# A change to a kernel

A Trainium2 kernel in Tile. Each change is traced through the code before it is run; then its result is given, and at the end why.

## The inputs

From the reference program:

~~~python
D_MODEL = 1024
BATCH = 1
SEQ = 1024
DEPTH = 1
CHUNK = 64
LEFT_CHUNKS = 8
BAND = (LEFT_CHUNKS + 1) * CHUNK
ATT_HEADS = 8
ATT_HEAD_DIM = 64
ATT_WIDTH = ATT_HEADS * ATT_HEAD_DIM
MAX_REL_DIST = 128
SGU_CHUNK = 128
SGU_GROUPS = 4
SGU_WIDTH = 512
SGU_GROUP_DIM = SGU_WIDTH // SGU_GROUPS
N_BRANCHES = 2
IN_WIDTH = 3 * ATT_WIDTH + 2 * SGU_WIDTH + N_BRANCHES * D_MODEL
D_FF = -(-(8 * D_MODEL) // (3 * 256)) * 256
EPS = 1e-6
kernel_name = "hybrid_chunk_attn_sgu_block"
_first_inputs = setup_inputs
_narrow_inputs = setup_inputs
~~~

The reference program's inputs, by name, type and shape:

~~~text
x: float32 [1, 1024, 1024]
norm_mix: float32 [1, 1024]
w_in: float32 [1, 1024, 4608]
att_rel_bias: float32 [1, 8, 257]
sgu_norm_gain: float32 [1, 512]
sgu_norm_bias: float32 [1, 512]
sgu_w: float32 [1, 4, 128, 128]
sgu_b: float32 [1, 4, 128]
w_br_att: float32 [1, 512, 1024]
w_br_sgu: float32 [1, 512, 1024]
b_gate: float32 [1, 2, 1024]
w_out: float32 [1, 1024, 1024]
norm_ffn: float32 [1, 1024]
w_ffn_in: float32 [1, 1024, 5632]
w_ffn_out: float32 [1, 2816, 1024]
norm_final: float32 [1024]
~~~

## The kernel

This version passes the check below. Parts that the changes do not touch are left out, as marked.

~~~python
from contextlib import ExitStack
from itertools import chain
import numpy as np
import concourse.bass as bass
import concourse.tile as tile
from concourse import mybir
from concourse._compat import with_exitstack
from concourse.masks import make_identity
F32 = mybir.dt.float32
F32R = mybir.dt.float32r
AF = mybir.ActivationFunctionType
OP = mybir.AluOpType
P = 128
D = 1024
S = 1024
KB = D // P
HALF = 512
NT = S // P
HEADS = 8
DH = 64
PAIRS = HEADS // 2
BANDT = 5
GROUPS = 4
DFF = 2816
FB = DFF // P
PARTS = 3
LAST = FB - 6 * PARTS
TAKE_F = (0, 2, 1, 2, 0, 2, 3, 2, 2, 4, 2, 1)
TAKE_G = (0, 2, 1, 1, 1, 3, 2, 2, 2, 2, 2, 1, 1, 1, 1, 1, 1, 2, 1, 1, 2, 0, 3)
EARLY = (0, 0, 0, 2, 2, 0, 0)
POOL_LO = (0, 2, 6)
SUMS = (0, 0, 1, 2, 2, 2, 0, 1, 3, 3, 1, 0, 1, 0, 0, 0, 0, 0, 0, 0)
LAZY = (0, 0, 1, 1, 1, 1, 1, 1, 1, 1, 1, 1, 1, 1, 1, 1, 1, 1, 1, 1)
TAKE = (2, 2, 1, 1, 1, 1, 1, 1, 1, 1, 1, 1, 1, 1, 1, 1, 1, 1, 1, 1)
LOW_G = ((0, 1, 1, 1, 0, 1, 0, 1, 1, 1, 0, 1, 0, 1, 1, 1, 0, 1, 0, 1, 1), (1, 0, 0, 0, 0, 1, 1, 0, 1, 0, 0, 1, 0, 0, 1, 0, 1, 1, 0, 0, 1))
SHARES = (((4, 5), (4, 4)), ((4, 3), (4, 4)), ((4, 3), (6, 4)), ((4, 4), (3, 3)))
WAKE = 18
SUM_AT, SPREAD_AT = 12, 8
EPS = 1e-6
NEG = -1e30
GELU_A = 0.044715
GELU_C = 0.7978845608028654
@with_exitstack
def encoder_block(ctx: ExitStack, tc: tile.TileContext, xT, w_in, w_v, w_vs, w_att, w_sgu, w_out,
                  w_ffn_in, w_ffn_out, rel, sgu_wT, sgu_rows, sgu_b, vecs, out):
    nc = tc.nc
    PSUM = bass.MemoryType.PSUM
    const = ctx.enter_context(tc.tile_pool(name="const", bufs=1))
    slots = ctx.enter_context(tc.tile_pool(name="slots", bufs=36))
    wpool = ctx.enter_context(tc.tile_pool(name="wpool", bufs=2))
    tmps = ctx.enter_context(tc.tile_pool(name="tmps", bufs=4))
    small = ctx.enter_context(tc.tile_pool(name="small", bufs=4))
    dram = ctx.enter_context(tc.tile_pool(name="dram", bufs=1, space=bass.MemoryType.DRAM))
    mixer = ctx.enter_context(ExitStack())
    more = mixer.enter_context(tc.tile_pool(name="more", bufs=4))
    ps_d = ctx.enter_context(tc.tile_pool(name="ps_d", bufs=2, space=PSUM))
    banks = ctx.enter_context(ExitStack())
    ps_w = banks.enter_context(tc.tile_pool(name="ps_w", bufs=1, space=PSUM))
    ctx.enter_context(tc.manual_schedule())
    def slot(name, shape=(P, S), dt=F32, pool=slots):
        return pool.tile(list(shape), dt, name=name, tag="slot")
    def tmp(name):
        return tmps.tile([P, HALF], F32, name=name, tag="tmp")
    halves = (slice(0, HALF), slice(HALF, S))
    psum = {"wide": ps_w, "dense": [(ps_d, "dense", 2)], "n": 0}
    def dense_ps(name):
        pools = psum["dense"]
        psum["n"] += 1
        pool, tag, bufs = pools[psum["n"] % len(pools)]
        return pool.tile([P, HALF], F32, name=name, tag=tag, bufs=bufs)
    def wide_ps(name, tag, shape=(P, S)):
        if psum["wide"] is None:
            return dense_ps(name)
        return psum["wide"].tile(list(shape), F32, name=name, tag=tag, bufs=1 + (tag == "v"))
    units = []
    def block(name, src, cols, keep=None, lo_engine=None):
        units.append(dict(name=name, src=src, cols=cols, keep=keep, lo_engine=lo_engine))
        return units[-1]
    state = {"dma": 0, "split": 0, "current": None, "due": None}
    def two_slots(name, pool=slots):
        return [slot(f"{name}_{part}", dt=F32R, pool=pool) for part in ("hi", "lo")]
    def hi_lo_slot(name):
        t = slot(name, (P, 2, HALF), F32R)
        return t[:, 0], t[:, 1]
    def weight_parts(name, pool=wpool):
        return [pool.tile([P, D], F32R, name=f"{name}_{part}", tag=part) for part in ("hi", "lo")]
    def dma_to(n):
        while state["dma"] < min(n, len(units)):
            u = units[state["dma"]]
            u["raw"] = wpool.tile([P, u["cols"]], F32, name=u["name"] + "_raw", tag="raw")
            nc.sync.dma_start(u["raw"], u["src"])
            state["dma"] += 1
# ... lines 93 to 105 left out
    def split_to(n):
        while state["split"] < min(n, len(units)):
            drain(state["current"] or split_unit(D))
    def split_some():
        if state["current"] is None and state["split"] < min(state["due"], len(units)):
            state["current"] = split_unit(HALF)
        if state["current"] is not None:
            next(state["current"], 0)
    def split_soon(n):
        if state["due"] is None:
            split_to(n)
        else:
            state["due"] = n
    def begin(u):
        n = units.index(u)
        split_to(n + 1)
        dma_to(n + 3)
        split_soon(n + 2)
    def split(dst, src, lo_engine=None):
        hi, lo = dst
        nc.scalar.copy(hi, src)
        (lo_engine or nc.gpsimd).tensor_tensor(out=lo, in0=src, in1=hi.bitcast(F32), op=OP.subtract)
    def passes(u, k, rhs):
        hi, lo = rhs
        wh, wl = u["hi"][:, k * P:(k + 1) * P], u["lo"][:, k * P:(k + 1) * P]
        return ((wh, hi), (wh, lo), (wl, hi))
    def half_unit(u, rhs, s, ps):
        kc = len(rhs)
        for k in range(kc):
            for i, (w, x) in enumerate(passes(u, k, rhs[k])):
                nc.tensor.matmul(ps, w, x[:, s], start=k == 0 and i == 0, stop=k == kc - 1 and i == 2)
                yield
    def put_low(low):
        engine, lo, src, hi = low.pop(0)
        engine.tensor_tensor(out=lo, in0=src, in1=hi, op=OP.subtract)
    def multiply(ps, weights, blocks, first):
        wh, wl = weights
        last = len(blocks) - 1
        for k, (hi, lo) in enumerate(blocks):
            ws = slice(k * P, (k + 1) * P)
            for n, (w, x) in enumerate(((wh, hi), (wh, lo), (wl, hi))):
                nc.tensor.matmul(ps, w[:, ws], x, start=first and k == 0 and n == 0, stop=k == last and n == 2,
                                 skip_group_check=True)
    pending = []
    def late_ops(keep, n=None):
        while len(pending) > keep and n != 0:
            if next(pending[0], 0) == 0:
                pending.pop(0)
            elif n is not None:
                n -= 1
    def dense(u, rhs, evac):
        begin(u)
        for half in range(2):
            ps = dense_ps(f"{u['name']}_{half}")
            s = slice(half * HALF, (half + 1) * HALF)
            late_ops(1)
            yield from half_unit(u, rhs, s, ps)
            if half:
                split_soon(units.index(u) + 3)
            ops = evac(half, s, ps)
            if ops is not None:
                pending.append(ops)
    def take(gen, n):
        for _ in range(n):
            if next(gen, 0) == 0:
                return
    def drain(*gens):
        for g in gens:
            for _ in g:
                pass
# ... lines 176 to 191 left out
    vec = const.tile([P, 40], F32, name="vec")
    nc.sync.dma_start(vec, vecs)
    g_mix, g_ffn, g_fin, b_gate = vec[:, 0:8], vec[:, 8:16], vec[:, 16:24], vec[:, 24:40]
    ident = const.tile([P, P], F32, name="ident")
    make_identity(nc, ident)
    ones = const.tile([P, 1], F32, name="ones")
    nc.gpsimd.memset(ones, 1.0)
    minus_half = const.tile([P, NT], F32, name="minus_half")
    nc.gpsimd.memset(minus_half, -0.5)
    def inverse_rms(name, ss, n):
        a = small.tile([P, n], F32, name=name + "_a", tag="rms_a")
        y = small.tile([P, n], F32, name=name + "_y", tag="rms_y")
        t = small.tile([P, n], F32, name=name + "_t", tag="rms_t")
        nc.vector.tensor_scalar(a, ss, 1.0 / D, EPS, op0=OP.mult, op1=OP.add)
        return newton(y, a, t)
    def newton(y, a, t):
        nc.gpsimd.tensor_tensor(out=y, in0=a, in1=minus_half[:, :a.shape[1]], op=OP.pow)
        nc.vector.scalar_tensor_tensor(t, y, -0.5, y, op0=OP.mult, op1=OP.mult)
        nc.vector.tensor_tensor(out=t, in0=t, in1=a, op=OP.mult)
        nc.vector.scalar_tensor_tensor(y, t, 1.5, y, op0=OP.add, op1=OP.mult)
        return y
    def sum_features(name, acc, n, tag="v"):
        ps = wide_ps(name, tag, (P, HALF if tag == "v" else S))
        for i in range(n):
            nc.tensor.matmul(ps[:, i:i + 1], acc[:, i * P:(i + 1) * P], ones, start=True, stop=True)
        return ps[:, :n]
    def spread(cols, ps, n):
        for i in range(n):
            nc.tensor.transpose(ps[:, i * P:(i + 1) * P], cols[:, i:i + 1].to_broadcast([P, P]), ident)
    xg = []
    acc = slot("acc")
    def load_x(k, parts=1):
        x.append(slot(f"x{k}"))
        xg.append((slot(f"xh{k}", dt=F32R), slot(f"xl{k}", dt=F32R)))
        for s in halves if parts == 2 else (slice(0, S),):
            nc.sync.dma_start(x[k][:, s], xT[k * P:(k + 1) * P, s])
            yield 1
            hi, lo = (part[:, s] for part in xg[k])
            nc.scalar.activation(hi, x[k][:, s], AF.Copy, scale=g_mix[:, k:k + 1])
            nc.vector.scalar_tensor_tensor(lo, x[k][:, s], g_mix[:, k:k + 1], hi.bitcast(F32),
                                           op0=OP.mult, op1=OP.subtract)
    def square_x(k):
        q = acc if k == 0 else slot(f"xq{k}")
        if k in POOL_SQUARES:
            nc.gpsimd.tensor_tensor(out=q, in0=x[k], in1=x[k], op=OP.mult)
        else:
            nc.scalar.activation(q, x[k], AF.Square)
        if k:
            nc.vector.tensor_tensor(out=acc, in0=acc, in1=q, op=OP.add)
    def load_first(c0, c1):
        s = slice(c0 * P, c1 * P)
        for u in (qw[0], kw[0]):
            if c0 == 0:
                for part in ("raw", "hi", "lo"):
                    u[part] = wpool.tile([P, D], F32 if part == "raw" else F32R, name=u["name"] + part, tag=part)
            nc.sync.dma_start(u["raw"][:, s], u["src"][:, s])
        yield 1
        for u in (qw[0], kw[0]):
            hi, lo, raw = (u[part][:, s] for part in ("hi", "lo", "raw"))
            nc.scalar.copy(hi, raw)
            nc.gpsimd.tensor_tensor(out=lo, in0=raw, in1=hi.bitcast(F32), op=OP.subtract)
    awake = wide_ps("awake", "s")[:, :P]
    warm = small.tile([P, 1], F32, name="warm", tag="warm", bufs=1)
    nc.scalar.activation(warm, ones, AF.Square)
    POOL_SQUARES = (2, 3)
# ... lines 257 to 274 left out
    for _ in range(WAKE):
# ... lines 276 to 283 left out
    def project(ps, pieces, t):
        for k in range(KB):
            u, i = pieces[k // 2], k % 2
            wh, wl = (u[part][:, i * HALF:(i + 1) * HALF] for part in ("hi", "lo"))
            hi, lo = (x[:, t * P:(t + 1) * P] for x in xg[k])
            for n, (a, b) in enumerate(((hi, wh), (hi, wl), (lo, wh))):
                nc.tensor.matmul(ps, a, b, start=k == 0 and n == 0, stop=k == KB - 1 and n == 2)
                yield
# ... lines 292 to 295 left out
    rstd_tok = const.tile([P, NT], F32, name="rstd_tok")
    def head_operands(j):
        return {n: slot(f"{n}{j}", dt=F32R) for n in ("qa", "qb", "ka", "kb", "kl")}
    def q_evac(o):
        def evac(half, s, ps):
            t = tmp("qt")
            nc.vector.scalar_tensor_tensor(t, ps, DH ** -0.5, rstd[:, s], op0=OP.mult, op1=OP.mult)
            yield 1
            nc.scalar.copy(o["qa"][:DH, s], t[:DH])
            yield 1
            nc.scalar.copy(o["qb"][DH:, s], t[DH:])
            yield 1
            nc.gpsimd.tensor_tensor(out=o["qa"][DH:, s], in0=t[:DH], in1=o["qa"][:DH, s].bitcast(F32), op=OP.subtract)
            nc.gpsimd.tensor_tensor(out=o["qb"][:DH, s], in0=t[DH:], in1=o["qb"][DH:, s].bitcast(F32), op=OP.subtract)
        return evac
# ... lines 311 to 355 left out
    def load_bias(h):
        b = apool.tile([P, band], F32, name=f"bias{h}", tag="bias", bufs=3)
        nc.sync.dma_start(b[:, 3 * P:], rel[h])
        biases[h] = b
    def fill_bias(h):
        b = biases[h]
        nc.scalar.copy(b[:, :3 * P], b[:, 3 * P:3 * P + 1].to_broadcast([P, 3 * P]))
        nc.gpsimd.memset(b[DH:, :64], NEG)
        nc.gpsimd.memset(b[:DH, band - 64:], NEG)
    steps = [(2 * j + n, (t + 4 * n) % NT) for j in range(PAIRS) for t in range(NT) for n in range(2)]
    live = {}
    def scores(i):
# ... lines 368 to 373 left out
        parts = 2 if nb == BANDT else 1
# ... lines 375 to 381 left out
        p = apool.tile([P, band], F32, name=f"p{i}", tag="p")
        low, tot, inv = (small.tile([P, 1], F32, name=f"{n}{i}", tag=n) for n in ("low", "tot", "inv"))
# ... lines 384 to 389 left out
    def exponents(i):
        e = live[i]
        nc.scalar.activation(e["p"], e["p"], AF.Exp, bias=e["low"], scale=-1.0, accum_out=e["tot"])
        nc.vector.reciprocal(e["inv"], e["tot"])
        nc.vector.tensor_scalar(e["p"], e["p"], e["inv"], None, op0=OP.mult)
    pairs = {}
    def turn(i):
# ... lines 397 to 402 left out
        if t % 2 == 0:
            pairs[h] = apool.tile([P, 2, band], F32R, name=f"pth{i}", tag="pth")
        hi = pairs[h][:, t % 2]
        lo = apool.tile([P, band], F32R, name=f"ptl{i}", tag="ptl")
# ... lines 407 to 413 left out
        hi, lo = e["pt"]
# ... lines 415 to 443 left out
    def put_values(i):
        h, t = steps[i]
        if t % 2 == 0:
            return
        ps = outs.pop(h)
        r = slice((h % 2) * DH, (h % 2) * DH + DH)
        dst = att[h // 2][r, (t - 1) * P:(t + 1) * P]
        low = apool.tile([P, 2 * P], F32, name=f"low{i}", tag="low", bufs=1)[:DH]
        nc.scalar.copy(low, ps[DH:])
        nc.vector.tensor_tensor(out=dst, in0=ps[:DH], in1=low, op=OP.add)
    def project_pair(j):
        qk[j] = head_operands(j)
        yield from dense(qw[j], xg, q_evac(qk[j]))
        yield from dense(kw[j], xg, k_evac(qk[j]))
    def gelu_ops(x):
        a = tmp("gelu")
        def cubic():
            nc.scalar.activation(a, x, AF.Square)
            yield 1
            nc.vector.tensor_scalar(a, a, GELU_A, 1.0, op0=OP.mult, op1=OP.add)
            yield 1
            nc.gpsimd.tensor_tensor(out=a, in0=a, in1=x, op=OP.mult)
            yield 1
            yield 1
        def rest(dst):
            nc.scalar.activation(a, a, AF.Tanh, scale=GELU_C)
            yield 1
            nc.vector.scalar_tensor_tensor(dst, a, 1.0, x, op0=OP.add, op1=OP.mult)
            yield 1
        return cubic, rest
    gu = []
    def project_u(g):
        def evac(half, s, ps):
            if half == 0:
                gu.append(slot(f"gu{g}", pool=more if g < 2 else slots))
            x = tmp("ux")
            nc.vector.tensor_tensor(out=x, in0=ps, in1=rstd[:, s], op=OP.mult)
            yield 1
            cubic, rest = gelu_ops(x)
            yield from cubic()
            yield from rest(gu[g][:, s])
        yield from dense(uw[g], xg, evac)
    early = {}
    def early_gate(b):
        def evac(half, s, ps):
            if half == 0:
                early[b] = slot(f"early{b}", pool=more if b else slots)
            nc.vector.tensor_tensor(out=early[b][:, s], in0=ps, in1=rstd[:, s], op=OP.mult)
            if b:
                gate_of_first(b, s)
        return evac
    def gate_of_first(b, s):
        gate = early[b][:, s]
        nc.scalar.activation(gate, gate, AF.Sigmoid, bias=b_gate[:, KB * b:KB * b + 1])
    with tc.tile_pool(name="apool", bufs=2) as apool:
# ... lines 499 to 542 left out
    late = mixer.enter_context(tc.tile_pool(name="late", bufs=6))
    psum.update(dense=[(ps_d, "dense", 2)] * 2 + [(ps_w, "v", 2)] * 2, n=-1)
    vh = []
    rows = slot("rows", (P, 2, HALF))
# ... lines 547 to 550 left out
    def gate_values():
# ... lines 552 to 556 left out
        agg = small.tile([P, NT, 2], F32, name="agg", tag="agg", bufs=1)
        scale = small.tile([P, NT], F32, name="lnr", tag="lnr", bufs=1)
        rest = {}
        def gelu_end(t):
            y = vh[t // 2][:, t % 2]
            drain(rest.pop(t)(y))
            stats = small.tile([P, 6], F32, name=f"stats{t}", tag="stats")
            nc.vector.bn_stats(stats, y)
            nc.vector.bn_aggr(agg[:, t], stats)
        def deviations(t0, n):
            a, s = (small.tile([P, n], F32, name=f"ln{x}{t0}", tag=f"ln{x}") for x in "as")
            r = scale[:, t0:t0 + n]
            nc.vector.tensor_scalar(a, agg[:, t0:t0 + n, 1], 0.25, EPS, op0=OP.mult, op1=OP.add)
            newton(r, a, s)
            nc.vector.tensor_scalar(r, r, 0.5, None, op0=OP.mult)
        def normalize(t):
            y = vh[t // 2][:, t % 2]
            nc.vector.scalar_tensor_tensor(y, y, agg[:, t, 0:1], rows[:, 0], op0=OP.subtract, op1=OP.mult)
            nc.vector.scalar_tensor_tensor(y, y, scale[:, t:t + 1], rows[:, 1], op0=OP.mult, op1=OP.add)
# ... lines 576 to 602 left out
    def mix_positions(g):
        pair = sgu[g] = two_slots(f"sgu{g}")
        mp = wide_ps(f"mix{g}", "st"[g % 2], (P, NT, P))
        for t in range(NT):
            nc.tensor.matmul(mp[:, t], vh[t // 2][:, t % 2, g * P:(g + 1) * P], mix[:, 0, g], start=True, stop=True)
        for half in range(2):
            s = slice(half * HALF, (half + 1) * HALF)
            m = tmp("mixed")
            nc.vector.tensor_tensor(out=m.rearrange("p (n t) -> p n t", n=4), in0=mp[:, 4 * half:4 * half + 4],
                                    in1=mix[:, 1, g][:, None, :].to_broadcast([P, 4, P]), op=OP.add)
            nc.vector.scalar_tensor_tensor(m, m, 0.5, gu[g][:, s], op0=OP.mult, op1=OP.mult)
            split([d[:, s] for d in pair], m)
    branch = {(b, half): [] for b in range(2) for half in range(2)}
    def of_branch(b, half, j):
        return branch[b, half][j // 2][:, j % 2]
    first_half = [None] * KB
    def split_merged(js):
        for j in js:
            if first_half[j - j % 2] is None:
                tiles = [slot(f"merged{part}{j}", (P, 2, HALF), F32R) for part in ("hi", "lo")]
                for n in range(2):
                    first_half[j - j % 2 + n] = [t[:, n] for t in tiles]
            nc.scalar.copy(first_half[j][0], of_branch(0, 0, j))
        yield 1
        for j in js:
            hi, lo = first_half[j]
            nc.vector.tensor_tensor(out=lo, in0=of_branch(0, 0, j), in1=hi.bitcast(F32), op=OP.subtract)
    def branch_evac(b, j):
        def evac(half, s, ps):
            if j % 2 == 0:
                branch[b, half].append(slot(f"br{b}_{half}_{j}", (P, 2, HALF)))
            dst = of_branch(b, half, j)
            if j:
                nc.scalar.copy(dst, ps)
            else:
                nc.vector.tensor_tensor(out=dst, in0=ps, in1=early[b][:, s], op=OP.mult)
                if b:
                    sum_ = of_branch(0, half, 0)
                    nc.gpsimd.tensor_tensor(out=sum_, in0=sum_, in1=dst, op=OP.add)
        return evac
    right_m, xn, low_m = {}, [], []
    def at(k, half):
        return xn[k][half] if k == KB - 1 else xn[k][:, halves[half]]
    def put_m(name, k, src, tiles, n, engine=nc.vector):
        hi, lo = (t[:, n] for t in tiles)
        right_m.setdefault(name, []).append((hi, lo))
        nc.scalar.copy(hi, src)
        low_m.append((engine, lo, src, hi.bitcast(F32)))
        if len(low_m) > 1:
            put_low(low_m)
    def minus(dst, a, b):
        nc.vector.tensor_tensor(out=dst, in0=a, in1=b, op=OP.subtract)
    def gate_operands():
        raw, tiles = [], None
# ... lines 657 to 659 left out
        def norm(k, s):
            last = k == KB - 1
            dst = tmp("xn7")[:, :] if last and s == halves[1] else raw[k][:, s]
            nc.vector.scalar_tensor_tensor(dst, raw[k][:, s], g_mix[:, k:k + 1], rstd[:, s], op0=OP.mult, op1=OP.mult)
            return dst
# ... lines 665 to 721 left out
        for n, _ in enumerate(dense(bw[0, j], attT, branch_evac(0, j))):
# ... lines 723 to 732 left out
    ps_f = ctx.enter_context(tc.tile_pool(name="ps_f", bufs=6, space=PSUM))
# ... lines 734 to 741 left out
    def load_gate(b, j, half=None):
        if j < KB:
            src = w_in[12 + KB * b + j]
            if b:
                raws_m[b, j, half] = places[:, half]
                nc.sync.dma_start(raws_m[b, j, half], src[:, halves[half]])
            else:
                t = wpool.tile([P, D], F32, name=f"wg{b}_{j}", tag="raw")
                nc.sync.dma_start(t, src)
                raws_m[b, j, 0], raws_m[b, j, 1] = (t[:, s] for s in halves)
    def prepare_m(n):
        while state_m["next"] < min(n, len(order_m)):
# ... lines 754 to 757 left out
            a11, a12, a21, a22 = (raws_m.get((b, j, half)) for b in range(2) for half in range(2))
            def combine(dst, op, x, y):
                nc.vector.tensor_tensor(out=dst, in0=x, in1=y, op=op)
                return dst
            if p == "6":
                live_m[j]["s3"] = combine(late.tile([P, HALF], F32, name=f"s3_{j}", tag="s3", bufs=1), OP.subtract, a11, a21)
# ... lines 764 to 776 left out
    def product_m(i):
        p, j = order_m[i]
        e = live_m[j]
        name, first = (f"p{p}", True) if p in "12" else bank_of[p]
        if first:
            e[name] = dense_ps(f"m{name}_{j}")
        multiply(e[name], [x[:, i % 2 * HALF:(i % 2 + 1) * HALF] for x in parts_m[i // 2]], right_m[moving[p]], first)
    def collect_m(i):
        p, j = order_m[i]
        e = live_m[j]
        def gate(b, x, src):
            nc.scalar.activation(x, src, AF.Sigmoid, bias=b_gate[:, KB * b + j:KB * b + j + 1])
        def op(engine, out, x, y, op):
            engine.tensor_tensor(out=out, in0=x, in1=y, op=op)
        vector, pool = nc.vector, nc.gpsimd if j < KB - 1 else nc.vector
        def whole():
            js = {2: (0, 1), 3: (2, 3), 5: (4, 5), 6: (6,), 7: (7,)}.get(j, ())
            if js:
                yield 1
                yield from split_merged(js)
                for n in js:
                    yield 1
                    dst = of_branch(0, int(n > 3), n % 4)
                    pool.tensor_tensor(out=dst, in0=of_branch(0, 1, n), in1=dst, op=OP.subtract)
        if p == "1":
            e["s"] = of_branch(1, j - 1, 0) if j < 3 else late.tile([P, HALF], F32, name=f"p1_{j}", tag="p1", bufs=1)
# ... lines 803 to 842 left out
        for n, _ in enumerate(dense(bw[1, j], sgu, branch_evac(1, j))):
# ... lines 844 to 855 left out
    def load_w(j):
        pool = wpool if j in (0, 2) else fpool if j in (4, 6) else None
        raws_w[j] = slot(f"wo{j}") if pool is None else pool.tile([P, D], F32, name=f"wo{j}", tag="raw")
        nc.sync.dma_start(raws_w[j], w_out[j])
    def combine_w(r):
        (a11, a12), (a21, a22) = ([raws_w[2 * r + row][:, s] for s in halves] for row in range(2))
        kept_w[r] = slot(f"wo_s{r}", (P, 2, HALF))
        s1, s4 = (kept_w[r][:, n] for n in range(2))
        minus_w[r] = combine(f"wo_s3_{r}", OP.subtract, a11, a21)
        yield 1
        nc.vector.tensor_tensor(out=s1, in0=a21, in1=a22, op=OP.add)
        yield 1
        minus(a11, s1, a11)
        yield 1
        minus(s4, a12, a11)
        yield 1
# ... lines 872 to 887 left out
    def operands_w():
        low, tiles = [], {}
        def put_w(name, k, src):
            if k % 2 == 0:
                tiles[name] = [slot(f"{name}w{x}{k}", (P, 2, HALF), F32R) for x in "hl"]
            hi, lo = (t[:, k % 2] for t in tiles[name])
            right_w.setdefault(name, []).append((hi, lo))
            nc.scalar.copy(hi, src)
            low.append((nc.gpsimd if k == 2 and name != "t2" else nc.vector, lo, src, hi.bitcast(F32)))
            if len(low) > 1:
                put_low(low)
        def m(half, k):
            return of_branch(0, half, k)
        for k in range(4):
            t2 = late.tile([P, HALF], F32, name=f"t2_{k}", tag="s3", bufs=1) if k == 0 else tmp(f"t2_{k}")
# ... lines 903 to 913 left out
    for i, (p, j) in enumerate(order_m):
# ... lines 915 to 923 left out
        for g in pending[:]:
            if next(g, 0) == 0:
                pending.remove(g)
        g = collect_m(i)
        if next(g, 0):
            pending.append(g)
        take(ending, (4, 3, 3, 3, 2, 2)[i] if i < 6 else 0)
    while pending:
        for g in pending[:]:
            if next(g, 0) == 0:
                pending.remove(g)
    mixer.close()
    ffn = ctx.enter_context(ExitStack())
    fpool = ffn.enter_context(tc.tile_pool(name="fpool", bufs=2))
    def ftmp(name):
        return fpool.tile([P, HALF], F32, name=name, tag="ftmp", bufs=6)
    h = []
    h_dram = dram.tile([KB, P, S], F32, name="h_dram")
    act_dram = dram.tile([FB, P, S], F32, name="act_dram")
    def add_squares(acc, x, first, engine):
        if first:
            nc.scalar.activation(acc, x, AF.Square)
            return
        q = tmp("sq")[:, :x.shape[1]]
        nc.scalar.activation(q, x, AF.Square)
        engine.tensor_tensor(out=acc, in0=acc, in1=q, op=OP.add)
    def residual(j):
        if j < KB:
            h.append(slot(f"h{j}"))
            nc.sync.dma_start(h[j], xT[j * P:(j + 1) * P, :])
    def operand(name):
        return [[slot(f"{name}{part}{i}", (P, 2, HALF), F32R) for i in range(2)] for part in "hl"]
    def put(name, k, src, lo_engine):
        split([x[k // 2][:, k % 2] for x in right[name]], src, lo_engine)
    right = {}
    exact = [slot(f"exact{i}", (P, 2, HALF)) for i in range(KB // 2)]
    def normed(k, s, bc, dst):
        nc.vector.scalar_tensor_tensor(dst, h[k][:, s], g_ffn[:, k:k + 1], bc, op0=OP.mult, op1=OP.mult)
    AHEAD = 4
    order = [("1", 0)] + [x for f in range(1, AHEAD) for x in (("1", f), ("2", f - 1))] + [("2", AHEAD - 1)]
    for f in range(FB):
        order += [("5", f)] * (f == 0 or f >= AHEAD) + [("6", f), ("3", f), ("7", f)]
        if f + 1 < AHEAD:
            order += [("5", f + 1), ("4", f)]
        elif f + 1 < FB:
            order += [("1", f + 1), ("4", f), ("2", f + 1)]
        else:
            order += [("4", f)]
    raws, sums, parts, state_f = {}, {}, {}, {"next": 0}
    def load_raw(f, i):
        name = f"f{'gu'[i]}{f}"
        pool = (fpool, wpool)[i if f < 2 else 1 - f % 2]
        t = slot(name) if 2 <= f < AHEAD else pool.tile([P, D], F32, name=name, tag="raw")
        nc.sync.dma_start(t, w_ffn_in[i * FB + f])
        raws.setdefault(f, []).append(t)
    def load_pair(f):
        if f < FB:
            load_raw(f, 0)
            load_raw(f, 1)
    def combine(name, op, x, y):
        t = fpool.tile([P, HALF], F32, name=name, tag="sum", bufs=3)
        nc.vector.tensor_tensor(out=t, in0=x, in1=y, op=op)
        return t
    def prepare_to(n):
        while state_f["next"] < min(n, len(order)):
            i = state_f["next"]
            p, f = order[i]
            if i % 2 == 0:
                parts[i // 2] = weight_parts(f"w{i}", (fpool, fpool, wpool, wpool)[i // 2 % 4])
            (g0, g1), (u0, u1) = ((x[:, :HALF], x[:, HALF:]) for x in (raws[f][0], raws[f][-1]))
            if p == "5":
                src = sums["s1"] = combine(f"s1_{f}", OP.add, u0, u1)
            elif p == "6":
                src = sums["s2"] = combine(f"s2_{f}", OP.subtract, sums["s1"], g0)
            elif p == "3":
                src = combine(f"s4_{f}", OP.subtract, g1, sums["s2"])
            elif p == "7":
                src = combine(f"s3_{f}", OP.subtract, g0, u0)
            else:
                src = {"1": g0, "2": g1, "4": u1}[p]
            c = slice(i % 2 * HALF, (i % 2 + 1) * HALF)
            split([x[:, c] for x in parts[i // 2]], src)
            if (p, f) == ("7", 1):
                load_pair(5)
            if p == "4" and (f == 1 or f > 3):
                load_pair(4 if f == 1 else f + 2)
            state_f["next"] += 1
    acc = [ftmp("acc0"), ftmp("acc1")]
    right_w.update(b11=first_half[:4], b21=first_half[4:])
    lazy = []
    def finish_row(j, half, first=False, last=False):
# ... lines 1015 to 1017 left out
        else:
            q = tmp("sq")
            nc.scalar.activation(q, x, AF.Square)
            if last:
                do_lazy(99)
            lazy.append(lambda: (nc.vector if last else nc.gpsimd).tensor_tensor(out=acc[half], in0=acc[half], in1=q, op=OP.add))
            if last:
                do_lazy(99)
        if half:
            nc.sync.dma_start(h_dram[j], h[j])
    def do_lazy(n):
        for _ in range(min(n, len(lazy))):
            lazy.pop(0)()
    def add_to(j, half, x, engine=nc.vector):
        dst = h[j][:, halves[half]]
        engine.tensor_tensor(out=dst, in0=dst, in1=x, op=OP.add)
    def collect_w(i):
# ... lines 1035 to 1037 left out
        if p == "1":
            x = ftmp(f"p1w{r}")
            nc.scalar.copy(x, ps)
            for row, half in ((1, 0), (0, 1), (1, 1)):
                lazy.append(lambda j=2 * r + row, half=half: add_to(j, half, x, nc.gpsimd))
        elif p == "2":
            add_to(2 * r, 0, ps)
            finish_row(2 * r, 0, r == 0)
        elif p == "6":
            add_to(2 * r, 1, ps)
        elif p == "7":
            add_to(2 * r + 1, 1, ps)
        elif p == "4":
            add_to(2 * r + 1, 0, ps)
            finish_row(2 * r + 1, 0, last=r == 3)
        elif p == "5":
            add_to(2 * r + 1, 1, ps)
            finish_row(2 * r + 1, 1, r == 0)
# ... lines 1056 to 1064 left out
    def first_operands(k):
        if k % 4 == 0:
            right[("b11", "b21")[k // 4]] = operand(("b11", "b21")[k // 4])
        blk = exact[k // 2][:, k % 2]
        normed(k, halves[0], bc, blk)
        put(("b11", "b21")[k // 4], k % 4, blk, nc.gpsimd if k in POOL_LO else nc.vector)
    AHEAD_W = [3] * 14 + [5] * 14
    combining = chain(*(combine_w(r) for r in range(4)))
    STAGE = order_w.index(("5", 0))
    for i, (p, r) in enumerate(order_w):
# ... lines 1075 to 1083 left out
        if n == 3:
            for f in range(AHEAD):
                load_raw(f, 0)
        if n == 6:
# ... lines 1088 to 1095 left out
        if n == 1:
            ps2 = dense_ps("bc2_0")
            spread(cols, ps2, 4)
            bc = ftmp("bc")
            nc.scalar.copy(bc, ps2)
        collect_w(i)
        take(combining, SUMS[i] if i < 20 else 0)
        do_lazy(LAZY[i] if i < 20 else 1)
        take(others_w, TAKE[i] if i < 20 else 9)
        for k in ((), (0,), (1,), (2,), (3,), (4,), (5,), (6, 7))[n] if n >= 0 else ():
            first_operands(k)
    live = {}
    def product(i):
        p, f = order[i]
        e = live.setdefault(f, {})
        name, first = bank_of[p]
        if first:
            e[name] = dense_ps(f"{name}_{f}")
        multiply(e[name], [x[:, i % 2 * HALF:(i % 2 + 1) * HALF] for x in parts[i // 2]],
                 [[x[k // 2][:, k % 2] for x in right[moving[p]]] for k in range(4)], first)
        if i % 2:
            del parts[i // 2]
    def store_act(f, half, x):
        nc.sync.dma_start(act_dram[f][:, halves[half]], x)
    def collect(i):
        p, f = order[i]
        e = live[f]
        if p == "1":
            if f < 2:
                e["sg"] = [ftmp(f"p1_{f}"), ftmp(f"g0_{f}")]
            else:
                t = slot(f"sg{f}", (P, 2, HALF))
                e["sg"] = [t[:, 0], t[:, 1]]
            nc.scalar.copy(e["sg"][0], e["c1"])
        elif p == "2":
            nc.scalar.activation(e["sg"][1], e["c1"], AF.Silu)
        elif p == "5":
            e["p15"] = ftmp(f"p15_{f}")
            nc.scalar.copy(e["p15"], e["c3"])
            nc.gpsimd.tensor_tensor(out=e["p15"], in0=e["p15"], in1=e["sg"][0], op=OP.add)
        elif p == "6":
            e["g"] = tmp(f"g{f}")
            nc.vector.tensor_tensor(out=e["g"], in0=e["c2"], in1=e["sg"][0], op=OP.add)
        elif p == "3":
            nc.vector.tensor_tensor(out=e["g"], in0=e["c3"], in1=e["g"], op=OP.add)
            nc.scalar.activation(e["g"], e["g"], AF.Silu)
        elif p == "7":
            u = tmp(f"u1_{f}")
            nc.vector.tensor_tensor(out=u, in0=e["c2"], in1=e["p15"], op=OP.add)
            nc.vector.tensor_tensor(out=u, in0=u, in1=e["g"], op=OP.mult)
            store_act(f, 1, u)
        else:
            u = tmp(f"u0_{f}")
            nc.vector.tensor_tensor(out=u, in0=e["c2"], in1=e["sg"][0], op=OP.add)
            nc.vector.tensor_tensor(out=u, in0=u, in1=e["sg"][1], op=OP.mult)
            store_act(f, 0, u)
            del live[f]
    b12, t12, b22 = [], [], []
    def at(tiles, k):
        return tiles[k // 2][:, k % 2]
    def fill(tiles, name):
        tiles.extend(slot(f"{name}{i}", (P, 2, HALF)) for i in range(2))
    def other_operands(bc):
        low = []
        def put_later(name, k, src):
            hi, lo = (x[k // 2][:, k % 2] for x in right[name])
            nc.scalar.copy(hi, src)
            low.append((nc.vector if k % 2 else nc.gpsimd, lo, src, hi.bitcast(F32)))
            if len(low) > 1:
                put_low(low)
        fill(b12, "b12")
        fill(t12, "t12")
        right["t1"] = operand("t1")
        for k in range(4):
            normed(k, halves[1], bc, at(b12, k))
            nc.vector.tensor_tensor(out=at(t12, k), in0=at(b12, k), in1=at(exact, k), op=OP.subtract)
            put_later("t1", k, at(t12, k))
            yield 1
        fill(b22, "b22f")
        right["t2"] = operand("t2")
        for k in range(4):
            normed(4 + k, halves[1], bc, at(b22, k))
            nc.vector.tensor_tensor(out=at(t12, k), in0=at(b22, k), in1=at(t12, k), op=OP.subtract)
            put_later("t2", k, at(t12, k))
            yield 1
        right["b22"] = operand("b22")
        for k in range(4):
            put_later("b22", k, at(b22, k))
            yield 1
        for name, tiles, x, y in (("t3", b12, b22, b12), ("t4", exact[2:], exact[2:], t12)):
            right[name] = operand(name)
            for k in range(4):
                nc.vector.tensor_tensor(out=at(tiles, k), in0=at(x, k), in1=at(y, k), op=OP.subtract)
                put_later(name, k, at(tiles, k))
                yield 1
        put_low(low)
    others = iter(())
    last_pair = order.index(("4", FB - 2))
    for i in range(last_pair - 5):
        prepare_to(i + 4)
        product(i)
        collect(i)
        if i == 0:
            load_raw(2, 1)
            load_raw(3, 1)
            cols = inverse_rms("rms2_1", sum_features("ss2_1", acc[1], 4), 4)
        if i == 1:
            bc = dense_ps("bc2_1")
            spread(cols, bc, 4)
            others = other_operands(bc)
        take(others, TAKE_F[i] if i < len(TAKE_F) else 2)
    order_g = [(0, r, p) for p, r in (("1", 0), ("1", 1), ("1", 2), ("2", 0), ("1", 3), ("2", 1), ("2", 2), ("2", 3))]
    order_g += [(c, r, p) for c in range(PARTS) for r in range(4) for p in ("1652734" if c else "65734")]
    fo = [block(f"fo{j}", w_ffn_out[j][:, PARTS * 6 * P:], LAST * P, keep=hi_lo_slot,
                lo_engine=nc.vector if j == 1 else None) for j in range(KB)]
    staged, right_g, act = {}, {}, {}
    W3 = 3 * P
    def stage_act(f):
        staged[f] = slot(f"stage{f}")
        nc.sync.dma_start(staged[f], act_dram[f])
    def operands_g(c):
        low = []
        one, two = ([staged.pop(6 * c + 3 * i + k) for k in range(3)] for i in range(2))
        x = {n: [t[:, halves[h]] for t in ts] for n, ts, h in
             (("b11", one, 0), ("b12", one, 1), ("b21", two, 0), ("b22", two, 1))}
        x.update(t1=x["b11"], t2=x["b11"], t3=x["b12"], t4=x["b21"])
        sums = dict(t1=("b12", "b11"), t2=("b22", "t1"), t3=("b22", "b12"), t4=("b21", "t2"))
        n = 0
        for name in ("b11", "t1", "t2", "b21", "t3", "b22", "t4") if c else ("b11", "b21", "t1", "t2", "t3", "b22", "t4"):
            right_g[c, name] = []
            for k in range(3):
                src = x[name][k]
                if name in sums:
                    y, z = (x[m][k] for m in sums[name])
                    nc.vector.tensor_tensor(out=src, in0=y, in1=z, op=OP.subtract)
                hi, lo = hi_lo_slot(f"{name}_{c}_{k}")
                right_g[c, name].append((hi, lo))
                nc.scalar.copy(hi, src)
                low.append((nc.vector if LOW_G[min(c, 1)][n] else nc.gpsimd, lo, src, hi.bitcast(F32)))
                n += 1
                if len(low) > 1:
                    put_low(low)
                yield 1
        put_low(low)
    rows_g, parts_g, sums_g, state_g = {}, {}, {}, {"next": 0}
    def load_rows(n):
        c, r = n // 4, n % 4
        if c < PARTS:
            rows_g[c, r] = []
            for j in (2 * r, 2 * r + 1):
                t = slot(f"fo{c}_{j}") if r % 2 or n == 2 else wpool.tile([P, D], F32, name=f"fo{c}_{j}", tag="raw")
                nc.sync.dma_start(t[:, :2 * W3], w_ffn_out[j][:, c * 2 * W3:(c + 1) * 2 * W3])
                rows_g[c, r].append(t)
    def prepare_g(n):
        while state_g["next"] < min(n, len(order_g)):
            i = state_g["next"]
            c, r, p = order_g[i]
            s_g = sums_g.setdefault(r, {})
            (a11, a12), (a21, a22) = ((t[:, :W3], t[:, W3:2 * W3]) for t in rows_g[c, r])
            def combine(name, op, x, y):
                t = tmp(f"{name}_{i}")[:, :W3]
                nc.vector.tensor_tensor(out=t, in0=x, in1=y, op=op)
                return t
            if p == "6":
                s_g["s1"] = combine("s1", OP.add, a21, a22)
                src = s_g["s2"] = combine("s2", OP.subtract, s_g["s1"], a11)
            elif p == "3":
                src = combine("s4", OP.subtract, a12, s_g["s2"])
            elif p == "7":
                src = combine("s3", OP.subtract, a11, a21)
            else:
                src = {"1": a11, "2": a12, "4": a22, "5": s_g.get("s1")}[p]
            t = wpool.tile([P, D], F32R, name=f"g{i}", tag=("hi", "lo")[i % 2])
            parts_g[i] = t[:, :W3], t[:, HALF:HALF + W3]
            split(parts_g[i], src)
            if p == "4":
                load_rows(4 * c + r + 2 if c else {0: 4, 3: 5}.get(r, 4 * PARTS))
            state_g["next"] += 1
    banks_g = {}
    def product_g(i):
        c, r, p = order_g[i]
        name, first = bank_of[p]
        if first:
            banks_g[name, r] = dense_ps(f"{name}_{c}_{r}")
        multiply(banks_g[name, r], parts_g.pop(i), right_g[c, moving[p]], first)
    def collect_g(i):
        c, r, p = order_g[i]
        if p == "1" and c == 0:
            nc.scalar.copy(first_g[:, r], banks_g["c1", r])
            return
        name, row, half = {"1": ("c1", None, None), "2": ("c1", 0, 0), "5": ("c3", 1, 1), "3": ("c3", 0, 1),
                           "6": ("c2", 0, 1), "7": ("c2", 1, 1), "4": ("c2", 1, 0)}[p]
        dst = first_g[:, r] if p == "1" else h[2 * r + row][:, halves[half]]
        nc.vector.tensor_tensor(out=dst, in0=dst, in1=banks_g[name, r], op=OP.add)
        if p == "4" and c == PARTS - 1:
            for row, half in ((0, 1), (1, 1), (1, 0)):
                dst = h[2 * r + row][:, halves[half]]
                nc.gpsimd.tensor_tensor(out=dst, in0=dst, in1=first_g[:, r], op=OP.add)
    def split_act(f):
        act[f] = two_slots(f"act{f}")
        split(act[f], staged.pop(f), nc.vector)
    coming = iter(())
    for i in range(last_pair - 5, len(order)):
        f = i - last_pair + 5
        if f < 6:
            stage_act(f)
        if order[i] == ("5", FB - 1):
            coming = operands_g(0)
            load_rows(0)
            load_rows(1)
            load_rows(2)
        prepare_to(i + 5)
        product(i)
        collect(i)
        take(coming, 2 if order[i] in (("5", FB - 1), ("6", FB - 1), ("3", FB - 1)) else 1)
        if order[i] == ("6", FB - 1):
            prepare_g(1)
            load_rows(3)
        if order[i] == ("7", FB - 1):
            prepare_g(3)
            product_g(0)
    prepare_g(4)
    ffn.close()
    gpool = ctx.enter_context(tc.tile_pool(name="gpool", bufs=1))
    h_all = gpool.tile([P, KB, S], F32, name="h_all", tag="h")
    h = [h_all[:, j] for j in range(KB)]
    first_g = gpool.tile([P, 4, HALF], F32, name="first_g", tag="first")
    for j in range(0, KB, 2):
        nc.sync.dma_start(h_all[:, j:j + 2], h_dram[j:j + 2].rearrange("k p t -> p k t"))
    later = [i for i in range(8) if order_g[i][2] == "2"]
    for i, (c, r, p) in enumerate(order_g):
        n = i - 28 * c
        prepare_g(i + 4)
        if i:
            product_g(i)
        if i not in later:
            collect_g(i)
        if n == i and 12 <= i < 16:
            collect_g(later[i - 12])
        f = n - (5 if c else 8)
        if 0 <= f < 6 and 6 * (c + 1) + f < FB:
            stage_act(6 * (c + 1) + f)
        if c + 1 < PARTS:
            if n == (12 if c else 14):
                coming = operands_g(c + 1)
        elif n in (12, 15, 18, 21):
            split_act(6 * PARTS + (n - 12) // 3)
        take(coming, TAKE_G[i] if i < len(TAKE_G) else 1)
        if i == len(order_g) - 4:
            split_to(units.index(fo[0]) + 1)
    act = [act[f] for f in range(6 * PARTS, FB)]
    acc = slot("acc3")
    begin(fo[0])
    token_parts = ((0, 512), (512, 768), (768, 1024))
    squares = {}
    def finish(i):
# ... lines 1352 to 1362 left out
        spread(cols, ps, n)
        rstd = tmp(f"rstd3_{i}")[:, :b - a]
        nc.scalar.copy(rstd, ps)
        yield 1
        for j in range(KB):
            pool = j % 3 == 2
            (nc.gpsimd if pool else nc.vector).tensor_tensor(
                out=h[j][:, s], in0=h[j][:, s], in1=rstd if pool else ps, op=OP.mult)
            if j in (0, 2, 5, 7):
                j0 = {0: 0, 2: 1, 5: 3, 7: 6}[j]
                rows = out[j0 * P:(j + 1) * P, s]
                nc.sync.dma_start(rows.rearrange("(k p) t -> p k t", p=P), h_all[:, j0:j + 1, s])
            yield 1
    end = iter(())
# ... lines 1377 to 1394 left out
def _blocks(w):
    k, n = w.shape[0] // P, w.shape[1] // P
    return np.ascontiguousarray(w.reshape(k, P, n, P).transpose(2, 1, 0, 3).reshape(n, P, k * P))
def _pieces(w):
    return np.ascontiguousarray(w.reshape(4, 2, P, HALF).transpose(0, 2, 1, 3).reshape(4, P, 2 * HALF))
def kernel(**inputs):
# ... lines 1401 to 1424 left out
    aps = {n[3:]: nc.dram_tensor(n, v.shape, mybir.dt.from_np(v.dtype), kind="ExternalInput").ap()
           for n, v in arrays.items()}
    out = nc.dram_tensor("out", (D, S), F32, kind="ExternalOutput").ap()
# ... lines 1428 to 1432 left out
~~~

## The check

Each version is built for the chip and then run in the instruction-level simulator with its race detector on. The run must end, and the outputs must be finite and agree with the reference within bounds. A version can fail by a data race, a semaphore race, a deadlock, NaN or inf, wrong values, a read of memory that it has not written, or a refusal by the build. The simulator fills memory that was never written with NaN and refuses most reads of bytes that still belong to an earlier tile. Tile gives a tile its slot at its first write; tiles of one tag take their slots in the order in which the code first writes them, while other ready work may be reordered; a deadlock over slots is found when the kernel is built. The race detector takes semaphore waits and drains, with what follows from them, as order. Queue order serves between TensorE's matmuls and transposes, except in the row-tile case below; on another engine it does not order a compute instruction's write after an earlier compute instruction's read, whatever the distance. It also counts as data races, when nothing orders them, two engines on one PSUM bank and 32-partition quadrant, reads included; two matmuls from different row tiles of one tiling mode into one bank and quadrant; and two Pool instructions in which different Q7 cores both read or both write the same 16 partitions, the cores being counted from each operand's start partition. A wait on an engine's compute instruction covers its earlier compute instructions. Most reads of SBUF or PSUM bytes last written under another tensor's name are refused, padding included.

## Change 1, to the kernel above

~~~diff
--- before.py
+++ after.py
@@ -29,6 +29,8 @@
 TAKE_G = (0, 2, 1, 1, 1, 3, 2, 2, 2, 2, 2, 1, 1, 1, 1, 1, 1, 2, 1, 1, 2, 0, 3)
 EARLY = (0, 0, 0, 2, 2, 0, 0)
 POOL_LO = (0, 2, 6)
+VECTOR_LO = "1247"
+MAKE_FROM = 30
 SUMS = (0, 0, 1, 2, 2, 2, 0, 1, 3, 3, 1, 0, 1, 0, 0, 0, 0, 0, 0, 0)
 LAZY = (0, 0, 1, 1, 1, 1, 1, 1, 1, 1, 1, 1, 1, 1, 1, 1, 1, 1, 1, 1)
 TAKE = (2, 2, 1, 1, 1, 1, 1, 1, 1, 1, 1, 1, 1, 1, 1, 1, 1, 1, 1, 1)
@@ -969,7 +971,7 @@
             order += [("1", f + 1), ("4", f), ("2", f + 1)]
         else:
             order += [("4", f)]
-    raws, sums, parts, state_f = {}, {}, {}, {"next": 0}
+    raws, sums, parts, state_f, low_f = {}, {}, {}, {"next": 0}, []
     def load_raw(f, i):
         name = f"f{'gu'[i]}{f}"
         pool = (fpool, wpool)[i if f < 2 else 1 - f % 2]
@@ -1002,7 +1004,14 @@
             else:
                 src = {"1": g0, "2": g1, "4": u1}[p]
             c = slice(i % 2 * HALF, (i % 2 + 1) * HALF)
-            split([x[:, c] for x in parts[i // 2]], src)
+            hi, lo = (x[:, c] for x in parts[i // 2])
+            nc.scalar.copy(hi, src)
+            while low_f:
+                put_low(low_f)
+            if f >= AHEAD and p in VECTOR_LO:
+                low_f.append((nc.vector, lo, src, hi.bitcast(F32)))
+            else:
+                nc.gpsimd.tensor_tensor(out=lo, in0=src, in1=hi.bitcast(F32), op=OP.subtract)
             if (p, f) == ("7", 1):
                 load_pair(5)
             if p == "4" and (f == 1 or f > 3):
@@ -1131,8 +1140,7 @@
             nc.scalar.activation(e["sg"][1], e["c1"], AF.Silu)
         elif p == "5":
             e["p15"] = ftmp(f"p15_{f}")
-            nc.scalar.copy(e["p15"], e["c3"])
-            nc.gpsimd.tensor_tensor(out=e["p15"], in0=e["p15"], in1=e["sg"][0], op=OP.add)
+            nc.vector.tensor_tensor(out=e["p15"], in0=e["c3"], in1=e["sg"][0], op=OP.add)
         elif p == "6":
             e["g"] = tmp(f"g{f}")
             nc.vector.tensor_tensor(out=e["g"], in0=e["c2"], in1=e["sg"][0], op=OP.add)
@@ -1189,7 +1197,47 @@
                 put_later(name, k, at(tiles, k))
                 yield 1
         put_low(low)
+    order_g = [(0, r, p) for p, r in (("1", 0), ("1", 1), ("1", 2), ("2", 0), ("1", 3), ("2", 1), ("2", 2), ("2", 3))]
+    order_g += [(c, r, p) for c in range(PARTS) for r in range(4) for p in ("1652734" if c else "65734")]
+    W3 = 3 * P
+    g_dram = dram.tile([len(order_g), P, 2 * W3], F32, name="g_dram")
+    def weights_g():
+        late_lo = []
+        def finish_lo():
+            for n, t, src in late_lo:
+                nc.vector.tensor_tensor(out=t[:, W3:2 * W3], in0=src, in1=t[:, :W3].bitcast(F32), op=OP.subtract)
+                nc.sync.dma_start(g_dram[n], t[:, :2 * W3].bitcast(F32))
+            late_lo.clear()
+        for c in range(PARTS):
+            for r in range(4):
+                rows = [slot(f"fo{c}_{j}") for j in (2 * r, 2 * r + 1)]
+                for t, j in zip(rows, (2 * r, 2 * r + 1)):
+                    nc.sync.dma_start(t[:, :2 * W3], w_ffn_out[j][:, c * 2 * W3:(c + 1) * 2 * W3])
+                yield 1
+                yield 1
+                (a11, a12), (a21, a22) = ((t[:, :W3], t[:, W3:2 * W3]) for t in rows)
+                kept = slot(f"gs{c}_{r}", (P, 2, HALF))
+                s1, s3 = (kept[:, n, :W3] for n in range(2))
+                for p in "1725634":
+                    if p == "7":
+                        nc.vector.tensor_tensor(out=s3, in0=a11, in1=a21, op=OP.subtract)
+                    elif p == "5":
+                        nc.vector.tensor_tensor(out=s1, in0=a21, in1=a22, op=OP.add)
+                    elif p == "6":
+                        nc.vector.tensor_tensor(out=a11, in0=s1, in1=a11, op=OP.subtract)
+                    elif p == "3":
+                        nc.vector.tensor_tensor(out=a12, in0=a12, in1=a11, op=OP.subtract)
+                    src = {"1": a11, "2": a12, "4": a22, "5": s1, "6": a11, "7": s3, "3": a12}[p]
+                    n = order_g.index((c, r, p))
+                    t = slot(f"g{n}", dt=F32R)
+                    nc.scalar.copy(t[:, :W3], src)
+                    finish_lo()
+                    late_lo.append((n, t, src))
+                    yield 1
+                finish_lo()
+                yield 1
     others = iter(())
+    making = weights_g()
     last_pair = order.index(("4", FB - 2))
     for i in range(last_pair - 5):
         prepare_to(i + 4)
@@ -1204,12 +1252,12 @@
             spread(cols, bc, 4)
             others = other_operands(bc)
         take(others, TAKE_F[i] if i < len(TAKE_F) else 2)
-    order_g = [(0, r, p) for p, r in (("1", 0), ("1", 1), ("1", 2), ("2", 0), ("1", 3), ("2", 1), ("2", 2), ("2", 3))]
-    order_g += [(c, r, p) for c in range(PARTS) for r in range(4) for p in ("1652734" if c else "65734")]
+        if i >= MAKE_FROM:
+            take(making, 1)
+    drain(making)
     fo = [block(f"fo{j}", w_ffn_out[j][:, PARTS * 6 * P:], LAST * P, keep=hi_lo_slot,
                 lo_engine=nc.vector if j == 1 else None) for j in range(KB)]
     staged, right_g, act = {}, {}, {}
-    W3 = 3 * P
     def stage_act(f):
         staged[f] = slot(f"stage{f}")
         nc.sync.dma_start(staged[f], act_dram[f])
@@ -1237,39 +1285,13 @@
                     put_low(low)
                 yield 1
         put_low(low)
-    rows_g, parts_g, sums_g, state_g = {}, {}, {}, {"next": 0}
-    def load_rows(n):
-        c, r = n // 4, n % 4
-        if c < PARTS:
-            rows_g[c, r] = []
-            for j in (2 * r, 2 * r + 1):
-                t = slot(f"fo{c}_{j}") if r % 2 or n == 2 else wpool.tile([P, D], F32, name=f"fo{c}_{j}", tag="raw")
-                nc.sync.dma_start(t[:, :2 * W3], w_ffn_out[j][:, c * 2 * W3:(c + 1) * 2 * W3])
-                rows_g[c, r].append(t)
+    parts_g, state_g = {}, {"next": 0}
     def prepare_g(n):
         while state_g["next"] < min(n, len(order_g)):
             i = state_g["next"]
-            c, r, p = order_g[i]
-            s_g = sums_g.setdefault(r, {})
-            (a11, a12), (a21, a22) = ((t[:, :W3], t[:, W3:2 * W3]) for t in rows_g[c, r])
-            def combine(name, op, x, y):
-                t = tmp(f"{name}_{i}")[:, :W3]
-                nc.vector.tensor_tensor(out=t, in0=x, in1=y, op=op)
-                return t
-            if p == "6":
-                s_g["s1"] = combine("s1", OP.add, a21, a22)
-                src = s_g["s2"] = combine("s2", OP.subtract, s_g["s1"], a11)
-            elif p == "3":
-                src = combine("s4", OP.subtract, a12, s_g["s2"])
-            elif p == "7":
-                src = combine("s3", OP.subtract, a11, a21)
-            else:
-                src = {"1": a11, "2": a12, "4": a22, "5": s_g.get("s1")}[p]
-            t = wpool.tile([P, D], F32R, name=f"g{i}", tag=("hi", "lo")[i % 2])
-            parts_g[i] = t[:, :W3], t[:, HALF:HALF + W3]
-            split(parts_g[i], src)
-            if p == "4":
-                load_rows(4 * c + r + 2 if c else {0: 4, 3: 5}.get(r, 4 * PARTS))
+            t = wpool.tile([P, D], F32R, name=f"g{i}", tag=("raw", "hi", "lo")[i % 3])
+            nc.sync.dma_start(t[:, :2 * W3].bitcast(F32), g_dram[i])
+            parts_g[i] = t[:, :W3], t[:, W3:2 * W3]
             state_g["next"] += 1
     banks_g = {}
     def product_g(i):
@@ -1301,16 +1323,12 @@
             stage_act(f)
         if order[i] == ("5", FB - 1):
             coming = operands_g(0)
-            load_rows(0)
-            load_rows(1)
-            load_rows(2)
         prepare_to(i + 5)
         product(i)
         collect(i)
         take(coming, 2 if order[i] in (("5", FB - 1), ("6", FB - 1), ("3", FB - 1)) else 1)
         if order[i] == ("6", FB - 1):
             prepare_g(1)
-            load_rows(3)
         if order[i] == ("7", FB - 1):
             prepare_g(3)
             product_g(0)
@@ -1325,7 +1343,7 @@
     later = [i for i in range(8) if order_g[i][2] == "2"]
     for i, (c, r, p) in enumerate(order_g):
         n = i - 28 * c
-        prepare_g(i + 4)
+        prepare_g(i + 6)
         if i:
             product_g(i)
         if i not in later:
~~~

### Trace

1. Hunks in order.
- Constants `VECTOR_LO = "1247"` and `MAKE_FROM = 30`.
- `low_f` list added beside `raws, sums, parts, state_f`.
- `prepare_to`: `split` becomes a scalar copy, a flush of `low_f`, then either a queued Vector low part or an immediate Pool one. Touches the `hi`/`lo` tags of fpool and wpool.
- `collect` for "5": `p15` is made by one Vector add from bank `c3`.
- `order_g` and `W3` move up; `g_dram` [84, P, 768] is new; `weights_g` uses tag "slot".
- The first loop takes one step of `making` from i = 30, then `drain(making)`.
- `load_rows` and the combining in `prepare_g` go; parts come by DMA from `g_dram` into wpool tags raw/hi/lo.
- The `load_rows` calls go; lookahead goes from i + 4 to i + 6.

2. Length of `order`. The start gives 1 + 6 + 1 = 8. f = 0 adds 6, f = 1 and 2 add 5 each, f = 3 adds 6 (8..29 in all). f = 4..20 adds 17 × 7 = 119, so 30..148. f = 21 adds 5, indices 149..153: "5","6","3","7","4". The total is 154 = 22 × 7, as it should be. `last_pair` = ("4", 20): f = 20 starts at 142, so it is 147. The first loop runs i = 0..141.

3. Deferred low parts, first trips: who writes `lo` before `multiply` reads it? For f < 4 Pool writes at once. The first deferral is ("1", 4) at index 27. Index 28 is ("4", 3), whose trip copies `hi` and runs `while low_f: put_low(low_f)`. The product of 27 comes after `prepare_to(31)`. Both instructions are emitted before the product, and Tile adds the semaphores.

4. Sources kept while deferred: can `src` change before the flush? For "7" it is the `sum` tile `s3_f`, bufs=3. The next trip may emit one `combine` before the flush. A new sum tile takes another of the three slots; `s1` and `s2` of f are past use after "3". For "1","2","4" the source is a raw tile. After ("4", f) is queued, `load_pair(f + 2)` writes new tiles of tag raw with bufs=2: f + 2 has the parity of f, so its two tiles go to the pool of f's pair, and they would reuse the slots of f, whose `u1` half the queued subtract still reads. The read is emitted at the next trip, after the new DMA. Does that break it? The DMA for f + 2 is traced before that read, yet it needs the slot. The raw tag of that pool (fpool for odd f, wpool for even f) holds two bufs; pair f occupies both. The second new tile, `fu{f+2}`, takes the slot of `fu{f}`, which is released only after its last reader, the queued subtract.

5. Does step 4's order close into a cycle? The DMA of `fu{f+2}` on the SP queue waits for the Vector subtract of ("4", f). That subtract waits for the scalar copy already emitted, and for Vector work before it. Between the two lie `product`, `collect` and one step of `making`. After ("4", f) at f ≥ 4 comes ("2", f + 1), whose source is `raws[f + 1]`, of the other pool, loaded long before. Its hi copy needs no new load. SP instructions in between are `weights_g` loads, behind the DMA on the queue. A Vector instruction before the subtract could wait for one of those: `weights_g` takes a row load, then two bare yields, then `s3`. One trip of `prepare_to` lies between takes, so the subtract is emitted before the dependent Vector work. No cycle is shown by these lines; how the builder places a slot requested ahead of a later-traced reader is its own matter and is not used for the verdict.

6. The last trips of the deferral. In the second loop `prepare_to(i + 5)` reaches 154 at i = 149. Index 152 is ("7", 21): `p in VECTOR_LO`, so it is queued. Index 153 is ("4", 21): its `hi` is copied, the flush writes 152's low part, then 153 itself is appended to `low_f`. `state_f["next"]` becomes 154, and every later `prepare_to` runs zero trips.
Does anything else empty `low_f`? `put_low(low)` in `other_operands` and `operands_g` acts on their own local lists. `prepare_g` and `weights_g` do not name it. All lines between this point and `product(153)` are printed. Nothing flushes it.

7. What `product(153)` reads. i // 2 = 76 and 76 % 4 = 0, so `parts[76]` is a new fpool pair. i % 2 = 1 gives columns 512:1024. `multiply` issues `(wl, hi)` for each of four blocks, with `wl` = `lo[:, 512:1024]`. Under this tile's name only columns 0:512 of `lo` were written, by 152's flush. Columns 512:1024 hold bytes of an earlier fpool `lo` tile (such as `parts[72]`). That read is refused. It occurs on every schedule, since no writer exists.

8. `p15`: `in0=e["c3"]` is the only PSUM operand, `sg[0]` is SBUF, the output is SBUF fp32. The Trainium skill (PSUM) allows one PSUM tensor input for Vector. The bank's next writer is ordered by Tile. Closed.

9. `weights_g` slots. From i = 30 the seven operands hold 28 slots and `sg` at most 2 (f and f + 1). Rows take 2, `kept` 1, g tiles 2 (new hi before the old one's low): 35 of 36. `others` has 20 steps and TAKE_F's twelve entries sum to 21, so it ends before 30. Making is 12 × 10 = 120 steps; 112 are taken in 30..141 and 8 drained. Closed.

10. `weights_g` values. "6" overwrites `a11` after "1" and "7" used it; pending then is "5" on `s1`. "3" overwrites `a12`; "2"'s low was emitted at "5". `order_g.index` finds each: c = 0 has "1" and "2" up front and five more. All 84 rows of `g_dram` are written, 768 columns each, and read 768 wide. Closed by `drain(making)` before the first `prepare_g`.

11. `prepare_g` lookahead: tags raw, hi, lo with bufs=2 hold six tiles; at trip i tile i + 5 takes the slot of i − 1, whose product is already emitted. At i = 80 `split_to` asks for `fo0`'s raw tile while g81 holds one raw slot; the other, from g78, is free. How many `fo` loads `split_unit` issues is in left-out lines.

12. Weighing. Step 7 is certain and independent of timing: the last low part stays in `low_f` while the matmul reads its columns. Steps 4 and 11 leave slot orders that could at most be possible build deadlocks. The forecast is a refused read of another tile's bytes at the product of ("4", 21).

Verdict before the run: it reads memory that it has not written, or goes out of bounds (chance of passing: 3 in 100).

### Result

The version read memory that it had not written, or went out of bounds.

~~~text
RuntimeError: Attempt to read data for sbuf tensor w152_lo_9744 (id: 1507) accessed memory that's potentially conflicting with
  - w144_lo_9561 (line 88, id: 1475)
~~~

## Trying a fix

Steps 6 and 7 found this fault. The message's w152_lo is the low tile of parts[76], whose columns 512:1024 stay unwritten because the entry of index 153 never leaves low_f; w144_lo is the parts[72] tile that held those bytes before.

~~~diff
--- before.py
+++ after.py
@@ -1018,4 +1018,6 @@
                 load_pair(4 if f == 1 else f + 2)
             state_f["next"] += 1
+            while low_f and state_f["next"] == len(order):
+                put_low(low_f)
     acc = [ftmp("acc0"), ftmp("acc1")]
     right_w.update(b11=first_half[:4], b21=first_half[4:])
~~~

When state_f reaches 154, the queued Vector subtract of ("4", 21) is emitted after its high copy and before product(153), so both column halves of w152_lo are written. It adds no tile, and its source is still held. The build already accepted the slot orders of steps 4 and 11. What remains is a fault that the simulator had not reached, in the parts read back from g_dram or the closing fo units; their printed widths and counts agree. Chance of passing: 86 in 100.

The patched version passed the check.

The run confirms that the flush at the end of trip 153 cures the fault: the low part is written before `product(153)`. It proves no other hunk alone, and the patched version was not run on a chip. The last subtract stays on Vector. It gives up that entry's deferral: the subtract is now issued in the same trip as its own `nc.scalar.copy`, right behind the Vector subtract of index 152. Alternatively the append condition could send index 153 to Pool.

## Why change 1 failed

The deciding rule is the check's: most reads of SBUF or PSUM bytes last written under another tensor's name are refused, and this matmul's is one of them. The missing write itself comes from the code. Before the change, `split` wrote every low part in its own trip, so no entry depended on a later one. By the code a chip would be harmed too: the matmul would multiply by a stale low part (not run).

The trace in hindsight. The forecast was right, and steps 6 and 7 decided it; step 7 also named the pair that the message confirms as the earlier owner. Recounted: 154 entries, `last_pair` 147, 120 steps of `making` with 112 taken and 8 drained, 84 rows of `g_dram`. Step 5 named only the loads of `weights_g` on the SP queue; `finish_lo` also issues stores to `g_dram` there, which likewise stand behind the DMA of `fu{f+2}`. Step 5 left open how a slot requested before the old tile's last reader is placed; step 11 rested on the left-out `split_unit`. The failing version was built and simulated, so neither gave a build deadlock there, and the patched version passed the check with both patterns in place.

To carry over. When a change defers a write to the next trip of a preparing loop, run the last trip by hand and find the line that empties the list before the last reader. Where no later trip or flush exists, the last item is never written.
